# A change to a kernel

A Trainium2 kernel in raw Bass. Each change is traced through the code before it is run; then its result is given, and at the end why.

## The inputs

From the reference program:

~~~python
D_MODEL = 2048
BATCH = 1
SEQ = 512
DEPTH = 1
DEC_BATCH = 1
DEC_SEQ = 32
PAST_LEN = 256
CHUNK = 64
N_META = 16
MIX_WIDTH = D_MODEL
HEAD_DIM = 128
ATTN_WIDTH = MIX_WIDTH // 2
CONV_WIDTH = MIX_WIDTH - ATTN_WIDTH
N_HEADS = ATTN_WIDTH // HEAD_DIM
CONV_GROUP = 128
CONV_K = 3
D_FF = ((8 * D_MODEL // 3 + 255) // 256) * 256
IN_WIDTH = 3 * ATTN_WIDTH + 3 * CONV_WIDTH
SPLITS = [ATTN_WIDTH, 2 * ATTN_WIDTH, 3 * ATTN_WIDTH, 3 * ATTN_WIDTH + CONV_WIDTH, 3 * ATTN_WIDTH + 2 * CONV_WIDTH]
Q_BLOCK = 128
EPS = 1e-6
SB_SCALE = HEAD_DIM ** -0.5
kernel_name = "hymba_stickbreak_shortconv_stream_step"
_drawn_inputs = setup_inputs
def setup_inputs(seed: int = 0) -> dict:
    key = jax.random.key(seed)
    ks = jax.random.split(key, 20)
    f32 = jnp.float32
    def nrm(k, shape, scale):
        return jax.random.normal(k, shape, f32) * scale
    def gain(k, shape):
        return 1.0 + 0.05 * jax.random.normal(k, shape, f32)
    return {
        "x_prompt": nrm(ks[0], (BATCH, SEQ, D_MODEL), 1.0),
        "x_sample": nrm(ks[1], (DEC_BATCH, DEC_SEQ, D_MODEL), 1.0),
        "cache_k": nrm(ks[2], (DEPTH, DEC_BATCH, PAST_LEN, N_HEADS, HEAD_DIM), 1.0),
        "cache_v": nrm(ks[3], (DEPTH, DEC_BATCH, PAST_LEN, N_HEADS, HEAD_DIM), 1.0),
        "state_conv": nrm(ks[4], (DEPTH, DEC_BATCH, CONV_K - 1, CONV_WIDTH), 1.0),
        "meta": nrm(ks[5], (N_META, D_MODEL), 1.0),
        "w_in": nrm(ks[6], (DEPTH, D_MODEL, IN_WIDTH), D_MODEL ** -0.5),
        "w_out": nrm(ks[7], (DEPTH, MIX_WIDTH, D_MODEL), MIX_WIDTH ** -0.5),
        "conv_w": nrm(ks[8], (DEPTH, CONV_K, CONV_WIDTH), CONV_K ** -0.5),
        "g_pre_mix": gain(ks[9], (DEPTH, D_MODEL)),
        "g_post_mix": gain(ks[10], (DEPTH, D_MODEL)),
        "g_attn_out": gain(ks[11], (DEPTH, ATTN_WIDTH)),
        "g_conv_out": gain(ks[12], (DEPTH, CONV_WIDTH)),
        "g_pre_ffn": gain(ks[13], (DEPTH, D_MODEL)),
        "g_post_ffn": gain(ks[14], (DEPTH, D_MODEL)),
        "w_gate": nrm(ks[15], (DEPTH, D_MODEL, D_FF), D_MODEL ** -0.5),
        "w_up": nrm(ks[16], (DEPTH, D_MODEL, D_FF), D_MODEL ** -0.5),
        "w_down": nrm(ks[17], (DEPTH, D_FF, D_MODEL), D_FF ** -0.5),
    }
def setup_inputs(seed=0):
    import zlib
    import numpy as np
    out = dict(_drawn_inputs(seed))
    spreads = {}
    factors = {}
    for name, (base, spread) in spreads.items():
        noise = np.random.default_rng([zlib.crc32(name.encode()), seed]).standard_normal(out[name].shape)
        drawn = base * np.exp(spread * noise) if base else spread * noise
        out[name] = __import__('jax').numpy.asarray(drawn.astype(out[name].dtype))
    for name, factor in factors.items():
        out[name] = (out[name] * factor).astype(out[name].dtype)
    return out
~~~

## The kernel

This version passes the check below. Parts that the changes do not touch are left out, as marked.

~~~python
from contextlib import ExitStack
import concourse.bass as bass
from concourse import mybir
F32 = mybir.dt.float32
F32R = mybir.dt.float32r
ALU = mybir.AluOpType
ACT = mybir.ActivationFunctionType
P = 128
EPS = 1e-6
def build_layer(nc, x_prompt, x_sample, cache_k, cache_v, state_conv, meta, w_in, w_out, conv_w,
                g_pre_mix, g_post_mix, g_attn_out, g_conv_out, g_pre_ffn, g_post_ffn,
                w_gate, w_up, w_down,
                y_prompt, y_sample, new_k_prompt, new_v_prompt, new_conv_prompt,
                new_k_sample, new_v_sample, new_conv_sample, h_scratch):
    D = x_prompt.shape[2]
    SEQ = x_prompt.shape[1]
    NMETA = meta.shape[0]
    TP = NMETA + SEQ
    TS = x_sample.shape[1]
    T = TP + TS
    HALF = T // 2
    LATE = slice(NMETA, T)
    LHALF = (T - NMETA) // 2
    KC = D // P
    HEADS = cache_k.shape[3]
    GROUPS = conv_w.shape[2] // P
    PAST = cache_k.shape[2]
    DFF = w_gate.shape[2]
    TAIL = TP % P
    MAIN = TP - TAIL
    QB = MAIN // P
    SCALE = float(P) ** -0.5
    assert ((T - NMETA) % 4, QB, TAIL, TS, PAST, HEADS, GROUPS) == (0, 4, 16, 32, 2 * P, 8, 8)
    TK = 8
    LEAD = 3
    SLOTS = 4
    PAIR_T = 12
    FRONT = 4
    FRONT_T = 2 * FRONT
    IN_T = FRONT_T + PAIR_T * GROUPS // 2
    QKV_STEPS = 3 * HEADS // 2
    IN_STEPS = QKV_STEPS - FRONT // 2
    OUT_T = 4 * KC + 6
    CH_OUT = IN_T // 2
    T_OUT = IN_T
    T_FF = IN_T + OUT_T
    KH = KC // 2
    TH = (T - NMETA) // 2
# ... lines 49 to 52 left out
    B11, B21, T2, T3, T1, T4, B22 = range(7)
    IN_B11, IN_B12, IN_B21, IN_B22 = range(4)
    A11, A12, S2, S3, S1, A22, S4 = range(7)
# ... lines 56 to 61 left out
    BANK = 512
    queries_of = [TP - max(NMETA, j * P) for j in range(QB)]
    B1, B2 = BANK, 2 * BANK
    B3 = B2 + queries_of[2]
    ZW = B3 + queries_of[3]
    BC = B1 + queries_of[1]
    BNN = BC + 2 * TS
# ... lines 69 to 73 left out
    C_PREMIX, C_POSTMIX = 40, 56
    C_ATTN, C_CONV = 72, 80
    C_PREFFN, C_POSTFFN = 88, 104
    NCOL = 120
    with ExitStack() as ctx:
        slab = ctx.enter_context(nc.sbuf_tensor("slab", [P, 212736 // 4], F32))
        slab_at = nc.sbuf_base - 212736
        def sb_at(name, at, shape, dt=F32):
            return nc.alloc_sbuf_tensor_at(name, shape, dt, offset=slab_at + at)
        def sem(name):
            return ctx.enter_context(nc.semaphore(name))
        act_hi = sb_at("act_hi", 0, [P, KC, T], F32R)
        act_lo = sb_at("act_lo", 35840, [P, KC, T], F32R)
        wide = sb_at("wide", 137216, [P, KC * T])
        wide_c = wide[:, :].rearrange("p (c t) -> p c t", c=KC)
        misc = sb_at("misc", 173056, [P, KC * T])
# ... lines 90 to 95 left out
        rstd = sb_at("rstd", 208896, [P, T])
        buf_g = sb_at("buf_g", 114816, [P, T])
        buf_e = sb_at("buf_e", 117056, [P, T])
        ff_hi = sb_at("ff_hi", 119296, [P, 4, T], F32R)
        ff_lo = sb_at("ff_lo", 128256, [P, 4, T], F32R)
        ident = sb_at("ident", 211136, [P, P])
# ... lines 102 to 105 left out
        cols = sb_at("cols", 212160, [P, NCOL])
        eps = sb_at("eps", 212640, [P, 1])
        sq_sums = sb_at("sq_sums", 212672, [P, 2, QB + 1])
# ... lines 109 to 147 left out
        IN_S_AT = {S2: 173056, S3: 190976, S1: 137216, S4: 155136}
# ... lines 149 to 154 stand in the diff
        h2_sq = [sb_at(f"h2_sq{t}", (0, 52224)[t], [P, KC, TH]) for t in range(2)]
# ... lines 156 to 164 left out
        LASTC = KC - 4
# ... lines 166 to 172 left out
        ff_scr = [nc.dram_tensor(f"ff_{part}_scr", (P, 7, FF // 2, TH), F32, kind="Internal").ap()
                  for part in ("hi", "lo")]
        qkv_scr = nc.dram_tensor("qkv_scr", (P, QKV_STEPS, 2, T), F32, kind="Internal").ap()
        sp_hi, sp_lo = (ff[:, :, :].rearrange("p f t -> p (f t)")[:, 0:ZW] for ff in (ff_hi, ff_lo))
# ... lines 177 to 188 stand in the diff
        acc_late = [ps[:, 2 * s:2 * s + 2, 0:LHALF] for s in range(2)]
        def x_bank(c, j):
            n = P if j < QB else TAIL + TS
            return ps[:, 2 + 2 * (c % 3) + j // 3, (j % 3) * P:(j % 3) * P + n]
        bank_a, bank_b, bank_c, bank_d = (ps[:, 4 + j, :] for j in range(4))
# ... lines 194 to 204 left out
        x_ready = sem("x_ready")
# ... lines 206 to 212 stand in the diff
        ms_log = sem("ms_log")
        rstd_ready = sem("rstd_ready")
        w_loaded = [sem(f"w_loaded{j}") for j in range(2)]
# ... lines 216 to 219 left out
        in_done = sem("in_done")
# ... lines 221 to 230 stand in the diff
        chunk_done = sem("chunk_done")
# ... lines 232 to 266 left out
        bank_b_clear = sem("bank_b_clear")
# ... lines 268 to 289 left out
        in_loaded = panel_loaded + [second_loaded]
# ... lines 291 to 324 left out
        def known(x):
            return isinstance(x, int)
        def loads_of(phase, k):
            per, r, first = phase
            return r * (per // 2) + (first + k) // 2 + 1
# ... lines 330 to 341 left out
        def x_arrived(j, h):
            return (x_loaded[0][h], 16 * 3) if j < 2 else (x_loaded[1][h], 16 * 4)
        block = ctx.enter_context(nc.Block())
        WIDER = 8
# ... lines 346 to 351 stand in the diff
                return t2_raw[:, :, :].rearrange("p k n -> p (k n)")
            if out_tile(phase, k) >= WIDER and k % 4 >= 2:
                return raw_more[:, (k % 2) * TK * P:(k % 2 + 1) * TK * P]
            return w_raw[:, (k % 2) * TK * P:(k % 2 + 1) * TK * P]
        def raw_loaded(phase, k):
            o = out_tile(phase, k)
            if o >= WIDER:
# ... lines 359 to 366 stand in the diff
            act = (act_hi, act_lo)[part]
            if q in (B11, B21):
                return act[:, KH * q + k, 0:HALF]
# ... lines 370 to 387 left out
        def round_weights(phase, k):
            t = tile_no(phase, k)
            nc.scalar.wait_ge(*raw_loaded(phase, k))
            if FRONT_T <= t < FRONT_T + SLOTS:
                nc.scalar.wait_ge(in_done, last_in_slot(t % SLOTS) + 1)
            elif out_tile(phase, k) >= 4 * KC + SLOTS:
                nc.scalar.wait_ge(product_done, k - SLOTS + 1)
            elif not known(t) or t >= SLOTS:
                nc.scalar.wait_ge(*tile_used(phase, k - SLOTS))
            nc.scalar.copy(w_hi[:, k % SLOTS, :], raw_slot(phase, k)).then_inc(hi_ready, 1)
        def rest_of_weights(phase, k, engine=nc.vector):
            t = tile_no(phase, k)
            engine.wait_ge(hi_ready, t + 1)
            engine.tensor_tensor(w_lo[:, k % SLOTS, :], raw_slot(phase, k),
                                 w_hi[:, k % SLOTS, :].bitcast(F32), ALU.subtract).then_inc(lo_ready, 1)
        def multiply(slot, nk, width, col, x_hi, x_lo, x_at, out, ks, first, last):
            half = out.shape[2]
            token = T - 2 * half
            hi = w_hi[:, slot, :].rearrange("p (k n) -> p k n", k=nk)
            lo = w_lo[:, slot, :].rearrange("p (k n) -> p k n", k=nk)
# ... lines 408 to 430 left out
            return (i // 5, i % 5 + 2) if i < 5 * EARLY else divmod(i + PRE, 7)
# ... lines 432 to 438 stand in the diff
            if step == 1:
                return panels[half], panel_loaded[half], before + (2 - half) * 16
# ... lines 441 to 475 left out
        h_scr = h_scratch
# ... lines 477 to 480 left out
        def _(sp):
            xp = x_prompt[0]
            def load_x(h):
# ... lines 484 to 486 left out
                for j in range(1, QB):
                    sp.dma_start(x_tok[j][:, f], xp[j * P - NMETA:(j + 1) * P - NMETA, f])\
                      .then_inc(x_arrived(j, h)[0], 16)
                sp.dma_start(x_tok[QB][0:TAIL, f], xp[SEQ - TAIL:SEQ, f]).then_inc(x_arrived(QB, h)[0], 16)
                sp.dma_start(x_tok[QB][TAIL:TAIL + TS, f], x_sample[0][:, f]).then_inc(x_arrived(QB, h)[0], 16)
            def load(phase, k, src):
                t = tile_no(phase, k)
                o = out_tile(phase, k)
                if o == 4 * KC + 5:
                    sp.wait_ge(lo_ready, t - 3)
                    sp.wait_ge(ms_ready, 4)
                elif o >= WIDER + 4:
# ... lines 499 to 505 stand in the diff
            def load_groups(p):
                phase = (PAIR_T, p, FRONT_T)
                for k in range(PAIR_T):
# ... lines 509 to 512 left out
            phase0 = (FRONT_T, 0, 0)
            def load_first(k):
# ... lines 515 to 529 stand in the diff
                sp.dma_start(in_raw[:, b, :].rearrange("p (k n) -> p k n", k=TK),
                             w_in_v[:, TK * half:TK * (half + 1), at_col:at_col + P]).then_inc(in_loaded[b], 16)
            load_x(0)
# ... lines 533 to 562 stand in the diff
            def load_out(q):
# ... lines 564 to 569 left out
            sp.wait_ge(mixed, HEADS + GROUPS)
# ... lines 571 to 578 stand in the diff
                    c0 = 4 * (q - 2)
                    sp.dma_start(resid[:, c0:c0 + 4, :], h_scr[:, c0:c0 + 4, :]).then_inc(h_loaded, 16)
# ... lines 581 to 625 left out
        def _(pe):
# ... lines 627 to 649 left out
            for c in range(KC + 3):
# ... lines 651 to 665 left out
                if c >= 3:
                    k = c - 3
                    if k % TK == 0:
                        pe.wait_ge(lo_ready, k // TK + 1)
                    pe.wait_ge(x_ready, k + 1)
# ... lines 671 to 676 left out
            def input_sums():
                pe.wait_ge(diag_ready, 1)
# ... lines 679 to 685 stand in the diff
                pe.wait_ge(added_up, KC - 1)
                for part, x in enumerate((total, square)):
                    if part:
                        pe.wait_ge(made, KC)
# ... lines 690 to 692 left out
                mm.then_inc(ms_ready, 1)
# ... lines 694 to 712 left out
            def exponents(a):
# ... lines 714 to 722 left out
                def last_queries(i, n):
                    end = key_block_at[i] % BANK + queries_of[i]
# ... lines 725 to 764 left out
            def turn_main(src, done, copied, bank_free):
# ... lines 766 to 769 left out
                mm.then_inc(done, 1)
            def turn_ends(i):
                pe.wait_ge(v_copied, i + 1)
                for j, src in enumerate((vT, kT)):
                    turn(bank_d[0:TAIL, j * P:(j + 1) * P], src[:, MAIN:TP], P)
                    mm = turn(bank_d[0:TS, (2 + j) * P:(3 + j) * P], src[:, TP:T], P)
# ... lines 776 to 785 stand in the diff
                    if j == 0:
                        if q == B11:
# ... lines 788 to 796 stand in the diff
                        if q == B21:
                            pe.wait_ge(in_added, in_adds(j - 1, B21))
                        if q == T3:
                            pe.wait_ge(in_added, in_adds(j - 1, T4))
                    if q in (T2, T1, T4):
                        pe.wait_ge(in_copied, in_copies(j, {T2: B11, T1: T2, T4: T3}[q]))
                    if q == B22:
                        pe.wait_ge(in_added, in_adds(j, T1))
                    slot = i % SLOTS
                    hi, lo = (w[:, slot, :].rearrange("p (k n) -> p k n", k=KH) for w in (w_hi, w_lo))
# ... lines 807 to 845 left out
            def out_part(e, half, ks):
                t, n = e // KC, e % KC
                slot = (2 * e + half) % SLOTS
                hi, lo = (w[:, slot, :].rearrange("p (k n) -> p k n", k=TK) for w in (w_hi, w_lo))
# ... lines 850 to 858 left out
            def out_sums(t):
# ... lines 860 to 864 left out
                mm.then_inc(ms_ready, 1)
            pe.wait_ge(chunk_copied, CH_OUT)
            lag = 2
            for c in range(KC + lag):
                for e, k in ((0, c), (1, c - lag)):
                    if not 0 <= k < KC:
                        continue
                    if k % TK == 0:
                        pe.wait_ge(lo_ready, T_OUT + 2 * e + k // TK + 1)
# ... lines 874 to 880 stand in the diff
                    pe.wait_ge(out_copied, e - 3)
                if e == KC:
                    pe.wait_ge(mix_late, 4)
                for half in range(2):
                    pe.wait_ge(lo_ready, T_OUT + 2 * e + half + 1)
# ... lines 886 to 893 left out
            def pre_product(k):
# ... lines 895 to 898 left out
                hi, lo = (w[:, k % SLOTS, :].rearrange("p (k n) -> p k n", k=TK) for w in (w_hi, w_lo))
# ... lines 900 to 1038 left out
        def _(act):
# ... lines 1040 to 1058 left out
            def make_rstd(r):
                act.wait_ge(ms_ready, r + 1)
                if r:
                    out = rstd[:, tokens_of((r - 1) // 2)]
                    A(out, ps[:, 3 + r, 0:TH], ACT.Ln, scale=-1.0 / D, bias=eps[:, 0:1]).then_inc(ms_log, 1)
                else:
                    out = rstd[:, 0:T]
                    A(out[:, 0:MAIN], bank_a[:, 0:MAIN], ACT.Ln, scale=-1.0 / D, bias=eps[:, 0:1])
                    A(out[:, MAIN:T], bank_b[:, 0:T - MAIN], ACT.Ln, scale=-1.0 / D, bias=eps[:, 0:1])\
                        .then_inc(ms_log, 1)
                act.wait_ge(ms_log, r + 1)
                A(out, out, ACT.Exp, scale=-0.5).then_inc(rstd_ready, 1)
# ... lines 1071 to 1079 left out
            def soft_begin(a):
# ... lines 1081 to 1083 left out
                for bank, at_z, n in parts:
                    last = A(relu[:, at_z:at_z + n], bank[:, 0:n], ACT.Relu)
# ... lines 1086 to 1094 left out
            def weights_of(a):
                act.wait_ge(e_ready, a + 1)
                for bank, at_z, n in parts:
                    last = A(soft[:, at_z:at_z + n], bank[:, 0:n], ACT.Exp)
                last.then_inc(w_made, 1)
            def square_mix(src, n, ready):
# ... lines 1101 to 1105 left out
                A(sq_hi, buf_e[:, NMETA:TP], ACT.Copy).then_inc(sq_hi_ready, 1)
            def square_row(src, out, made, added_up, c):
# ... lines 1108 to 1111 left out
                A(out, src, ACT.Square).then_inc(made, 1)
            for at_col, rows in ((C_STATE, state_conv[0, 0]), (C_CONVW, conv_w[0]),
                                 (C_PREMIX, g_pre_mix), (C_POSTMIX, g_post_mix),
                                 (C_ATTN, g_attn_out), (C_CONV, g_conv_out),
# ... lines 1116 to 1162 stand in the diff
                    nc.scalar.wait_ge(*tile_used((FRONT_T, 0, 0), FRONT_T - SLOTS + i))
# ... lines 1164 to 1176 stand in the diff
            def in_finish(j):
                s = j + FRONT // 2
                in_copy(j, B22, "a", 0, 1)
                act.wait_ge(in_copied, in_copies(j, B22))
                act.wait_ge(in_added, in_adds(j, T4))
                act.dma_start(qkv_scr[:, s, :, :], in_out[:, s % 2, :, :]).then_inc(in_stored[s % 2], 16)
# ... lines 1183 to 1207 stand in the diff
                if j:
# ... lines 1209 to 1211 left out
                s = j + FRONT // 2
                act.wait_ge(in_stored[s % 2], 16 * (s // 2))
                in_copy(j, B11, "a", 0, 0)
# ... lines 1215 to 1225 stand in the diff
            load_cache(kc_v, 0, kc_tok, kc_loaded)
# ... lines 1227 to 1487 left out
        def _(dve):
            V = nc.vector
            def column(at_col):
                return cols[:, bass.ds(at_col, 1)] if not known(at_col) else cols[:, at_col:at_col + 1]
# ... lines 1492 to 1534 left out
            def conv(g):
                dve.wait_ge(u_ends, g + 1)
                taps = [column(g + C_CONVW + GROUPS * j) for j in range(3)]
                for j in range(3):
                    if j:
                        dve.wait_ge(conv_step, 4 * g + j)
                    for to, n, at_u in ((0, SEQ, NMETA), (SEQ, TS, TP + 2)):
                        x = uext[:, at_u + j:at_u + j + n]
                        if j == 0:
                            last = V.tensor_scalar(y_conv[:, to:to + n], x, taps[0], None, ALU.mult)
                        else:
                            last = V.scalar_tensor_tensor(out=y_conv[:, to:to + n], in0=x, scalar=taps[j],
                                                          in1=y_conv[:, to:to + n], op0=ALU.mult, op1=ALU.add)
                    last.then_inc(conv_step, 1)
                dve.wait_ge(conv_step, 4 * g + 3)
                V.tensor_tensor(y_conv[:, :], y_conv[:, :], bT[:, LATE], ALU.mult).then_inc(conv_step, 1)
            def conv_input(no, par, g):
# ... lines 1552 to 1556 left out
                V.tensor_tensor(uext[:, 4 + TP:4 + T], acc[par][:, 1, TP - HALF:HALF], cT[:, TP:T],
                                ALU.mult).then_inc(chunk_copied, 1)
# ... lines 1559 to 1561 left out
                V.tensor_copy(ulast[:, 0:2, bass.ds(g, 1)], uext[:, TP:2 + TP].unsqueeze(2))
# ... lines 1563 to 1574 stand in the diff
            V.tensor_copy(cols[:, :], bank_d[:, 0:NCOL]).then_inc(cols_ready, 1)
# ... lines 1576 to 1598 stand in the diff
                V.tensor_copy(in_halves(in_out[:, c // 2, c % 2, :]), acc[c % 2]).then_inc(chunk_copied, 1)
            def in_tile_rest(i):
                dve.wait_ge(in_hi, i + 1)
                V.tensor_tensor(w_lo[:, i % SLOTS, :], in_raw_tile(i % 7), w_hi[:, i % SLOTS, :].bitcast(F32),
                                ALU.subtract).then_inc(in_lo, 1)
            def in_combine(j, q):
# ... lines 1605 to 1657 stand in the diff
                in_tile_rest(7 * j + T3)
                in_combine(j, T4)
                in_tile_rest(7 * j + T1)
# ... lines 1661 to 1663 left out
                if more:
                    in_tile_rest(7 * (j + 1) + B11)
                    in_combine(j + 1, T1)
                in_add(j, T1, "a", 1, 1)
                if more:
# ... lines 1669 to 1682 stand in the diff
                for s in range(6):
                    rest_of_weights((PAIR_T, p, FRONT_T), 6 * u + s + LEAD)
# ... lines 1685 to 1719 left out
            def mix_rest(c):
# ... lines 1721 to 1723 left out
                V.tensor_tensor(mx_lo[0][:, (c + 1) % KC, :], wide_c[:, c, tokens_of(0)], mx_hi[0][:, c, :].bitcast(F32),
                                ALU.subtract).then_inc(mix_split[1], 1)
            def mix_rest_late(g):
                dve.wait_ge(mix_hi, KC + g + 1)
                for c, n in ((4 * g, 4),) if g < 3 else ((12, 3), (15, 1)):
                    at = (c + 1) % KC
# ... lines 1730 to 1737 stand in the diff
                if c == 9:
                    rest_of_squares(HEADS + GROUPS - 1)
            rest_of_weights((4, 0, T_OUT), LEAD + 1)
# ... lines 1741 to 1743 left out
            V.tensor_copy(relu[0:4 * GROUPS, 0:P], bank_a[0:4 * GROUPS, 0:P]).then_inc(ulast_copied, 1)
            def scale_mix(t, g):
                if g == 0:
                    dve.wait_ge(rstd_ready, 2 + 2 * t)
# ... lines 1748 to 1760 left out
            def normalize(t, c0, n):
                for c in range(c0, c0 + n):
                    x = resid[:, c, tokens_of(t)]
                    last = V.scalar_tensor_tensor(out=x, in0=x, scalar=column(c + C_PREFFN), in1=rstd[:, tokens_of(t)],
# ... lines 1765 to 2014 left out
        def add_square(pool, total, square, made, added_up, c):
            pool.wait_ge(made, c + 1)
            if c == 0:
                ins = nc.gpsimd.tensor_copy(total, square)
            else:
                pool.wait_ge(added_up, c)
                ins = nc.gpsimd.tensor_tensor(total, total, square, ALU.add)
            ins.then_inc(added_up, 1)
        @block.gpsimd
        def _(pool):
            G = nc.gpsimd
            G.memset(neg1, -1.0).then_inc(const_ready, 1)
            G.memset(ident[:, :], 0.0).then_inc(pool_step, 1)
            pool.wait_ge(pool_step, 1)
            G.affine_select(out=ident[:, :], in_=ident[:, :], compare_op=ALU.not_equal, fill=1.0, base=0,
                            pattern=[[-1, P]], channel_multiplier=1).then_inc(const_ready, 1)
# ... lines 2031 to 2047 stand in the diff
                    x = buf[0:n, at_z:at_z + n]
                    last = G.affine_select(out=x, in_=x, compare_op=ALU.is_gt, fill=0.0, base=first,
                                           pattern=[[1, n]], channel_multiplier=-1)
                last.then_inc(ready, 1)
# ... lines 2052 to 2054 left out
            for c in range(TK):
                pool.wait_ge(mix_hi, c + 1)
                G.tensor_tensor(mx_lo[0][:, c + 1, :], wide_c[:, c, tokens_of(0)], mx_hi[0][:, c, :].bitcast(F32),
                                ALU.subtract).then_inc(mix_split[0], 1)
            for t in range(2):
                for c in range(KC - 1):
                    total, square = buf_g[:, tokens_of(t)], squares[c % 2][:, t * TH:(t + 1) * TH]
                    pool.wait_ge(sq_made, KC * t + c + 1)
                    if c == 0:
                        ins = G.tensor_copy(total, square)
                    else:
                        pool.wait_ge(sq_added, (KC - 1) * t + c)
                        ins = G.tensor_tensor(total, total, square, ALU.add)
# ... lines 2068 to 2095 left out
~~~

## The check

Each version is built for the chip and then run in the instruction-level simulator with its race detector on. The run must end, and the outputs must be finite and agree with the reference within bounds. A version can fail by a data race, a semaphore race, a deadlock, NaN or inf, wrong values, a read of memory that it has not written, or a refusal by the build. The simulator fills memory that was never written with NaN and refuses most reads of bytes that still belong to an earlier tile. The race detector takes semaphore waits and drains, with what follows from them, as order. Queue order serves between TensorE's matmuls and transposes, except in the row-tile case below; on another engine it does not order a compute instruction's write after an earlier compute instruction's read, whatever the distance. It also counts as data races, when nothing orders them, two engines on one PSUM bank and 32-partition quadrant, reads included; two matmuls from different row tiles of one tiling mode into one bank and quadrant; and two Pool instructions in which different Q7 cores both read or both write the same 16 partitions, the cores being counted from each operand's start partition. A wait on an engine's compute instruction covers its earlier compute instructions. Most reads of SBUF or PSUM bytes last written under another tensor's name are refused, padding included.

## Change 1, to the kernel above

~~~diff
--- before.py
+++ after.py
@@ -149,6 +149,7 @@
         in_s = {x: sb_at(f"in_s{x}", at, [P, 2, KH, HALF], F32R) for x, at in IN_S_AT.items()}
         in_s_raw = {x: sb_at(f"in_s_raw{x}", at + 8960, [P, KH, HALF]) for x, at in IN_S_AT.items()}
         in_a22 = sb_at("in_a22", IN_S_AT[S1], [P, KH, HALF])
+        in_a11 = in_s_raw[S4]
         in_raw = sb_at("in_raw", 104448, [P, 4, TK * P])
         in_t2 = sb_at("in_t2", 120832, [P, TK * P])
         in_out = sb_at("in_out", 124928, [P, 2, 2, T])
@@ -177,12 +178,20 @@
         sq_hi = ff_hi[:, :, :].rearrange("p f t -> p (f t)")[:, ZW + P:ZW + P + SEQ]
         sq_lo = ff_lo[:, :, :].rearrange("p f t -> p (f t)")[:, ZW:ZW + SEQ]
         x_tok = [wide[:, j * D:(j + 1) * D] for j in range(QB)] + [misc[:, 0:D]]
-        RING = 8
-        end = D + RING * T
-        h_ring = misc[:, D:end].rearrange("p (s t) -> p s t", s=RING)
+        H_NEAR = 12
+        end = D + H_NEAR * T
+        h_near = misc[:, D:end].rearrange("p (s t) -> p s t", s=H_NEAR)
+        h_more = sb_at("h_more", 120832, [P, KC - H_NEAR, T])
         col_rows = wide[0:NCOL, QB * D:QB * D + P]
-        squares_out = misc[:, end:end + D].rearrange("p (s n) -> p s n", s=2)
-        assert end + D <= KC * T
+        assert end <= KC * T
+        def h_turn(c):
+            return h_near[:, c, :] if c < H_NEAR else h_more[:, c - H_NEAR, :]
+        XQ = 4
+        XQ_N = D // XQ
+        SQUARES = XQ * (QB + 1)
+        x_again = sb_at("x_again", 133888, [P, XQ_N])
+        diag = sb_at("diag", 133888, [P, T])
+        sq_acc = rstd[:, 0:SQUARES].rearrange("p (h j) -> p h j", h=XQ)
         squares = [buf_e[:, LATE], w_raw[:, RAW:RAW + T - NMETA]]
         ps = ctx.enter_context(nc.psum_tensor("ps", [P, 8, 512], F32))
         acc = [ps[:, 2 * s:2 * s + 2, 0:HALF] for s in range(2)]
@@ -206,7 +215,8 @@
         x_squared = sem("x_squared")
         x_summed = sem("x_summed")
         diag_ready = sem("diag_ready")
-        h_stored = [sem(f"h_stored{j}") for j in range(RING)]
+        h_stored = sem("h_stored")
+        x_reloaded = sem("x_reloaded")
         sq_made = sem("sq_made")
         sq_added = sem("sq_added")
         ms_ready = sem("ms_ready")
@@ -221,10 +231,9 @@
         in_copied = sem("in_copied")
         in_added = sem("in_added")
         in_stored = [sem(f"in_stored{j}") for j in range(2)]
-        a_loaded = [sem(f"a_loaded{j}") for j in range(2)]
-        in_s_scaled = sem("in_s_scaled")
         in_s_made = sem("in_s_made")
-        in_s3_made = sem("in_s3_made")
+        in_s_hi = sem("in_s_hi")
+        in_s_lo = sem("in_s_lo")
         hi_ready = sem("hi_ready")
         lo_ready = sem("lo_ready")
         first_used = sem("first_used")
@@ -346,6 +355,8 @@
         def out_tile(phase, k):
             return 4 * phase[1] + k if phase[0] == 4 else -1
         def raw_slot(phase, k):
+            if phase[0] == FRONT_T:
+                return in_raw[:, k % 4, :]
             if out_tile(phase, k) == 4 * KC + 5:
                 return last_early[:, :]
             if out_tile(phase, k) == 4 * KC + 4:
@@ -359,8 +370,17 @@
                 in_place = (o - WIDER) // 4 + 1
                 if k % 4 >= 2:
                     return out_loaded[k % 2], 16 * in_place
-                return w_loaded[k % 2], 16 * (loads_of((4, WIDER // 4, T_OUT), k % 2 - 2) + in_place)
-            return w_loaded[k % 2], 16 * loads_of(phase, k)
+                return w_loaded[k % 2], 16 * (loads_of((4, WIDER // 4, T_OUT), k % 2 - 2) - FRONT_T // 2 + in_place)
+            if phase[0] == FRONT_T:
+                return in_loaded[k % 4], 16 * (k // 4 + 1)
+            return w_loaded[k % 2], 16 * (loads_of(phase, k) - FRONT_T // 2)
+        def in_arrived(j, b):
+            return in_loaded[b], 16 * (FRONT_T // 4 + j + 1)
+        SUMS_STEP = (SQUARES + 2) // 3
+        assert SUMS_STEP + 1 < IN_STEPS
+        def x_reloads(k):
+            j = k % (QB + 1)
+            return 16 * (sum(2 if i % (QB + 1) in (0, QB) else 1 for i in range(k + 1)))
         def last_in_slot(slot):
             return max(i for i in range(7 * IN_STEPS - SLOTS, 7 * IN_STEPS) if i % SLOTS == slot)
         def in_x(q, part, k):
@@ -432,7 +452,7 @@
         def tokens_of(t):
             return slice(NMETA + t * TH, NMETA + (t + 1) * TH)
         def panel_of(step, half):
-            before = 16 * IN_STEPS
+            before = 16 * (FRONT_T // 4 + IN_STEPS)
             if step == 0:
                 return ((panels[0], panel_loaded[0], before + 16) if half == 0
                         else (second_panel, second_loaded, before + 16))
@@ -499,7 +519,10 @@
                     sp.wait_ge(lo_ready, t - 3)
                 elif o >= WIDER + 2:
                     sp.wait_ge(norm_summed, HEADS + GROUPS)
-                elif not known(t) or t >= 2:
+                elif t < FRONT_T:
+                    if t >= 4:
+                        sp.wait_ge(lo_ready, t - 3)
+                else:
                     sp.wait_ge(lo_ready, t - 1)
                 dst = raw_slot(phase, k).rearrange("p (k n) -> p k n", k=src.shape[-2])
                 sp.dma_start(dst, src).then_inc(raw_loaded(phase, k)[0], 16)
@@ -515,15 +538,24 @@
                 c, half = k // 2, k % 2
                 at_col = HEAD_COLS[c // 2] + c % 2 * P
                 load(phase0, k, w_in_v[:, TK * half:TK * (half + 1), at_col:at_col + P])
-            def load_block(x, c0, t, done):
-                sp.dma_start(x[:, :, :], h_scr[:, c0:c0 + KH, t * HALF:(t + 1) * HALF]).then_inc(done, 16)
+            def load_x_again(k):
+                part, j = k // (QB + 1), k % (QB + 1)
+                f = slice(part * XQ_N, (part + 1) * XQ_N)
+                if k:
+                    sp.wait_ge(x_squared, k)
+                if j == 0:
+                    sp.dma_start(x_again[0:NMETA, :], meta[:, f]).then_inc(x_reloaded, 16)
+                    sp.dma_start(x_again[NMETA:P, :], xp[0:P - NMETA, f]).then_inc(x_reloaded, 16)
+                elif j < QB:
+                    sp.dma_start(x_again[:, :], xp[j * P - NMETA:(j + 1) * P - NMETA, f]).then_inc(x_reloaded, 16)
+                else:
+                    sp.dma_start(x_again[0:TAIL, :], xp[SEQ - TAIL:SEQ, f]).then_inc(x_reloaded, 16)
+                    sp.dma_start(x_again[TAIL:TAIL + TS, :], x_sample[0][:, f]).then_inc(x_reloaded, 16)
             def load_in_tile(j, b):
                 if j:
                     sp.wait_ge(in_lo, 7 * (j - 1) + {IN_B11: T1, IN_B12: T3, IN_B21: T4, IN_B22: B22}[b] + 1)
-                elif b in (IN_B11, IN_B12):
-                    sp.wait_ge(lo_ready, FRONT_T - 1 + b)
                 else:
-                    sp.wait_ge(ms_ready, 1)
+                    sp.wait_ge(lo_ready, FRONT_T - 3 + b)
                 s = j + FRONT // 2
                 half, n = {IN_B11: (0, 0), IN_B12: (0, 1), IN_B21: (1, 0), IN_B22: (1, 1)}[b]
                 at_col = HEAD_COLS[s % 3] + (2 * (s // 3) + n) * P
@@ -533,30 +565,21 @@
             load_first(0)
             load_x(1)
             load_x(2)
-            load_first(1)
+            for k in range(1, 4):
+                load_first(k)
             for j in range(QB + 1):
                 sp.wait_ge(*x_arrived(j, 2))
             for c in range(KC):
-                if c in (8, 12):
-                    load_first(c // 4)
                 sp.wait_ge(h_left, c + 1)
                 sp.wait_ge(h_right, c + 1)
-                sp.dma_start(h_scr[:, c, :], h_ring[:, c % RING, :]).then_inc(h_stored[c % RING], 16)
-            for k in range(4, 6):
-                load_first(k)
-            for j in range(RING):
-                sp.wait_ge(h_stored[j], 16 * (KC // RING))
-            sp.wait_ge(x_ready, KC)
-            sp.wait_ge(x_squared, 2 * (QB + 1))
-            load_block(in_s_raw[S1], 0, 1, a_loaded[0])
-            load_block(in_s_raw[S2], 0, 0, a_loaded[0])
-            load_block(in_a22, KH, 1, a_loaded[1])
-            load_block(in_s_raw[S4], KH, 0, a_loaded[1])
-            for k in range(6, FRONT_T):
+                sp.dma_start(h_scr[:, c, :], h_turn(c)).then_inc(h_stored, 16)
+            for k in range(4, FRONT_T):
                 load_first(k)
             for j in range(IN_STEPS):
-                for b in ((IN_B12, IN_B11, IN_B21, IN_B22) if j else (IN_B11, IN_B12, IN_B21, IN_B22)):
+                for m, b in enumerate((IN_B12, IN_B11, IN_B21, IN_B22) if j else (IN_B11, IN_B12, IN_B21, IN_B22)):
                     load_in_tile(j, b)
+                    if j and m < 3 and 3 * (j - 1) + m < SQUARES:
+                        load_x_again(3 * (j - 1) + m)
             sp.wait_ge(in_lo, 7 * (IN_STEPS - 1) + T1 + 1)
             for p in range(GROUPS // 2):
                 load_groups(p)
@@ -571,8 +594,7 @@
             sp.wait_ge(conv_stored, 32)
             sp.wait_ge(k_stored, 48 * HEADS)
             sp.wait_ge(v_stored, 48 * HEADS)
-            for j in range(RING):
-                sp.wait_ge(h_stored[j], 16 * (KC // RING))
+            sp.wait_ge(h_stored, 16 * KC)
             for q in range(2, KC):
                 load_out(q)
                 if q < 6:
@@ -679,7 +701,7 @@
                 for j in range(QB + 1):
                     n = P if j < QB else TAIL + TS
                     mm = nc.tensor.matmul((bank_a, bank_b)[j // 4][:, j % 4 * P:j % 4 * P + n], neg1[0:n, :],
-                                          buf_e[0:n, j * P:j * P + n], start=j % 4 == 0, stop=True,
+                                          diag[0:n, j * P:j * P + n], start=j % 4 == 0, stop=True,
                                           skip_group_check=True)
                 mm.then_inc(ms_ready, 1)
             def row_sums(added_up, made, total, square):
@@ -776,10 +798,11 @@
                 mm.then_inc(ends_turned, 1)
             def front_chunk(c, points):
                 chunk((FRONT_T, 0, 0), 2 * c, c, points)
-            front_chunk(1, [input_sums] + [lambda: None] * 3)
-            for c in range(2, FRONT):
+            for c in range(1, FRONT):
                 front_chunk(c, [lambda: None] * 4)
             for j in range(IN_STEPS):
+                if j == SUMS_STEP + 1:
+                    input_sums()
                 for q in range(7):
                     i = 7 * j + q
                     pe.wait_ge(in_lo, i + 1)
@@ -788,9 +811,8 @@
                             pe.wait_ge(chunk_copied, FRONT - 1)
                         if q == T3:
                             pe.wait_ge(chunk_copied, FRONT)
-                            pe.wait_ge(in_s3_made, 2)
-                        if q in (T2, T1, B22):
-                            pe.wait_ge(in_s_made, {T2: 4, T1: 5, B22: 6}[q])
+                        if q in (T2, T3, T1, B22):
+                            pe.wait_ge(in_s_lo, {T2: 1, T3: 2, T1: 3, B22: 4}[q])
                     else:
                         if q == B11 and j >= 2:
                             pe.wait_ge(in_copied, in_copies(j - 2, B22))
@@ -874,7 +896,7 @@
                     if e == 0:
                         pe.wait_ge(*mix_chunk(c))
                     out_part(e, k // TK, [k % TK])
-                if c == 6:
+                if c == 10:
                     last_norm_and_rows()
             for e in range(2, 2 * KC):
                 if e >= 4:
@@ -1116,47 +1138,31 @@
                                  (C_PREFFN, g_pre_ffn), (C_POSTFFN, g_post_ffn)):
                 rows = rows.rearrange("a (g p) -> (a g) p", p=P)
                 act.dma_start(col_rows[at_col:at_col + rows.shape[0], :], rows).then_inc(cols_loaded, 16)
-            def square_x(h, j):
+            def square_x(k):
+                part, j = k // (QB + 1), k % (QB + 1)
                 n = P if j < QB else TAIL + TS
-                k = (QB + 1) * h + j
-                for part in ((0, 1), (2,))[h]:
-                    act.wait_ge(*x_arrived(j, part))
-                if k >= 2:
-                    act.wait_ge(x_squared, k - 1)
-                A(squares_out[0:n, k % 2, :],
-                  x_tok[j][0:n, h * D // 2:(h + 1) * D // 2], ACT.Square,
-                  accum_out=sq_sums[0:n, h, j:j + 1]).then_inc(x_squared, 1)
+                act.wait_ge(x_reloaded, x_reloads(k))
+                A(x_again[0:n, :], x_again[0:n, :], ACT.Square,
+                  accum_out=sq_acc[0:n, part, j:j + 1]).then_inc(x_squared, 1)
             act.wait_ge(const_ready, 4)
-            A(rstd[:, 0:1], eps[:, 0:1], ACT.Copy)
+            A(sq_sums[:, 1, 0:1], eps[:, 0:1], ACT.Copy)
             def copy_right(c):
                 act.wait_ge(x_turned, c + 1)
-                if c >= RING:
-                    act.wait_ge(h_stored[c % RING], 16 * (c // RING))
-                    act.wait_ge(x_ready, c - RING + 1)
-                A(h_ring[:, c % RING, 3 * P:T], ps[:, 3 + 2 * (c % 3), 0:T - 3 * P], ACT.Copy)\
+                A(h_turn(c)[:, 3 * P:T], ps[:, 3 + 2 * (c % 3), 0:T - 3 * P], ACT.Copy)\
                     .then_inc(h_right, 1)
             copy_right(0)
             round_weights((FRONT_T, 0, 0), 0)
             for c in range(KC):
-                s = c % RING
                 if c + 1 < KC:
                     copy_right(c + 1)
                 if c == 0:
                     act.wait_ge(cols_ready, 1)
                 act.wait_ge(h_left, c + 1)
                 act.wait_ge(h_right, c + 1)
-                A(act_hi[:, c, :], h_ring[:, s, :], ACT.Copy, scale=cols[:, C_PREMIX + c:C_PREMIX + c + 1])\
+                A(act_hi[:, c, :], h_turn(c), ACT.Copy, scale=cols[:, C_PREMIX + c:C_PREMIX + c + 1])\
                     .then_inc(x_hi_ready, 1)
-                if c % 2:
-                    square_x(c // 2 // (QB + 1), c // 2 % (QB + 1))
-                if c in (6, 12):
-                    round_weights((FRONT_T, 0, 0), c // 6)
-            for j in range(KC // 2 - QB - 1, QB + 1):
-                square_x(1, j)
-            def scale_block(x, c0):
-                for k in range(KH):
-                    last = A(x[:, k, :], x[:, k, :], ACT.Copy, scale=cols[:, C_PREMIX + c0 + k:C_PREMIX + c0 + k + 1])
-                last.then_inc(in_s_scaled, 1)
+                if c in (6, 11, 13):
+                    round_weights((FRONT_T, 0, 0), {6: 1, 11: 2, 13: 3}[c])
             def in_tile_high(i):
                 j, q = i // 7, i % 7
                 if i < SLOTS:
@@ -1164,13 +1170,13 @@
                 else:
                     act.wait_ge(in_done, i - SLOTS + 1)
                 if q in (B11, B21):
-                    act.wait_ge(in_loaded[IN_B11 if q == B11 else IN_B21], 16 * (j + 1))
+                    act.wait_ge(*in_arrived(j, IN_B11 if q == B11 else IN_B21))
                 elif q != B22:
                     act.wait_ge(in_t_made, 4 * j + {T1: 1, T2: 2, T3: 3, T4: 4}[q])
                 nc.scalar.copy(w_hi[:, i % SLOTS, :], in_raw_tile(q)).then_inc(in_hi, 1)
-            def in_s_high(x, *ready):
-                act.wait_ge(*ready)
-                nc.scalar.copy(in_s[x][:, 0, :, :], in_s_raw[x][:, :, :]).then_inc(in_s_scaled, 1)
+            def in_s_high(x, made):
+                act.wait_ge(in_s_made, made)
+                nc.scalar.copy(in_s[x][:, 0, :, :], in_s_raw[x][:, :, :]).then_inc(in_s_hi, 1)
             def in_copy(j, q, letter, t, n):
                 act.wait_ge(in_done, 7 * j + q + 1)
                 A(out_quarter(j, t, n), in_bank(j, letter), ACT.Copy).then_inc(in_copied, 1)
@@ -1183,25 +1189,17 @@
             def store_front(s):
                 act.wait_ge(chunk_copied, 2 * s + 2)
                 act.dma_start(qkv_scr[:, s, :, :], in_out[:, s % 2, :, :]).then_inc(in_stored[s % 2], 16)
-            for t in range(LEAD, 6):
+            for t in range(4, 7):
                 round_weights((FRONT_T, 0, 0), t)
-            make_rstd(0)
-            act.wait_ge(a_loaded[0], 32)
-            scale_block(in_s_raw[S1], 0)
-            scale_block(in_s_raw[S2], 0)
-            round_weights((FRONT_T, 0, 0), 6)
-            act.wait_ge(a_loaded[1], 32)
-            scale_block(in_a22, KH)
-            scale_block(in_s_raw[S4], KH)
+            in_s_high(S2, 6)
+            in_s_high(S3, 4)
             round_weights((FRONT_T, 0, 0), 7)
+            in_tile_high(B11)
+            in_s_high(S1, 5)
+            in_s_high(S4, 8)
             store_front(0)
-            in_tile_high(B11)
-            in_s_high(S2, in_s_made, 2)
             in_tile_high(B21)
-            in_s_high(S3, in_s3_made, 1)
             in_tile_high(T2)
-            in_s_high(S1, in_s_made, 1)
-            in_s_high(S4, in_s_made, 3)
             for j in range(IN_STEPS):
                 more = j + 1 < IN_STEPS
                 in_tile_high(7 * j + T3)
@@ -1215,11 +1213,19 @@
                 in_tile_high(7 * j + T1)
                 in_tile_high(7 * j + T4)
                 in_copy(j, T2, "a", 1, 0)
+                if 3 * j < SQUARES:
+                    square_x(3 * j)
                 in_tile_high(7 * j + B22)
                 in_copy(j, T3, "b", 1, 1)
+                if 3 * j + 1 < SQUARES:
+                    square_x(3 * j + 1)
                 if more:
                     for q in (B11, B21, T2):
                         in_tile_high(7 * (j + 1) + q)
+                if 3 * j + 2 < SQUARES:
+                    square_x(3 * j + 2)
+                if j == SUMS_STEP:
+                    make_rstd(0)
             for j in range(2):
                 act.wait_ge(in_stored[j], 16)
             load_qkv(0)
@@ -1563,12 +1569,11 @@
                 V.tensor_copy(ulast[:, 2:4, bass.ds(g, 1)], uext[:, 2 + T:4 + T].unsqueeze(2))\
                     .then_inc(u_ends, 1)
             V.memset(eps[:, :], EPS)
+            V.memset(sq_acc, 0.0)
             V.memset(sq_sums[:, :, :], 0.0).then_inc(const_ready, 1)
             def copy_left(c):
                 dve.wait_ge(x_turned, c + 1)
-                if c >= RING:
-                    dve.wait_ge(h_stored[c % RING], 16 * (c // RING))
-                V.tensor_copy(h_ring[:, c % RING, 0:3 * P], ps[:, 2 + 2 * (c % 3), 0:3 * P])\
+                V.tensor_copy(h_turn(c)[:, 0:3 * P], ps[:, 2 + 2 * (c % 3), 0:3 * P])\
                     .then_inc(h_left, 1)
             copy_left(0)
             dve.wait_ge(cols_turned, 1)
@@ -1576,23 +1581,26 @@
             rest_of_weights((FRONT_T, 0, 0), 0)
             dve.wait_ge(cols_ready, 1)
             for c in range(KC):
-                s = c % RING
                 if c + 1 < KC:
                     copy_left(c + 1)
                 dve.wait_ge(x_hi_ready, c + 1)
-                V.scalar_tensor_tensor(out=act_lo[:, c, :], in0=h_ring[:, s, :], scalar=column(C_PREMIX + c),
+                V.scalar_tensor_tensor(out=act_lo[:, c, :], in0=h_turn(c), scalar=column(C_PREMIX + c),
                                        in1=act_hi[:, c, :].bitcast(F32), op0=ALU.mult,
                                        op1=ALU.subtract).then_inc(x_ready, 1)
-            dve.wait_ge(lo_ready, LEAD)
+                if c in (6, 11, 13):
+                    rest_of_weights((FRONT_T, 0, 0), {6: 1, 11: 2, 13: 3}[c])
             def diagonals():
-                dve.wait_ge(x_squared, 2 * (QB + 1))
-                V.tensor_tensor(sq_sums[:, 0, :], sq_sums[:, 0, :], sq_sums[:, 1, :], ALU.add)\
+                dve.wait_ge(x_squared, SQUARES)
+                V.tensor_tensor(sq_acc[:, 0:2, :], sq_acc[:, 0:2, :], sq_acc[:, 2:4, :], ALU.add)\
                     .then_inc(x_summed, 1)
                 dve.wait_ge(x_summed, 1)
+                V.tensor_tensor(sq_acc[:, 0, :], sq_acc[:, 0, :], sq_acc[:, 1, :], ALU.add)\
+                    .then_inc(x_summed, 1)
+                dve.wait_ge(x_summed, 2)
                 for j in range(QB + 1):
                     n = P if j < QB else TAIL + TS
-                    ins = V.tensor_scalar(buf_e[0:n, j * P:j * P + n], ident[0:n, 0:n],
-                                          sq_sums[0:n, 0, j:j + 1], None, ALU.mult)
+                    ins = V.tensor_scalar(diag[0:n, j * P:j * P + n], ident[0:n, 0:n],
+                                          sq_acc[0:n, 0, j:j + 1], None, ALU.mult)
                 ins.then_inc(diag_ready, 1)
             def copy_front(c):
                 dve.wait_ge(chunk_done, c + 1)
@@ -1605,53 +1613,59 @@
                 b11, b12, b21, b22 = (in_raw[:, b, :] for b in (IN_B11, IN_B12, IN_B21, IN_B22))
                 t2 = in_t2[:, :]
                 if q == T1:
-                    dve.wait_ge(in_loaded[IN_B11], 16 * (j + 1))
-                    dve.wait_ge(in_loaded[IN_B12], 16 * (j + 1))
+                    dve.wait_ge(*in_arrived(j, IN_B11))
+                    dve.wait_ge(*in_arrived(j, IN_B12))
                 if q == T2:
-                    dve.wait_ge(in_loaded[IN_B22], 16 * (j + 1))
+                    dve.wait_ge(*in_arrived(j, IN_B22))
                     dve.wait_ge(in_t_made, 4 * j + 1)
                 if q == T4:
                     dve.wait_ge(in_t_made, 4 * j + 2)
                 out, x, y = {T1: (b11, b12, b11), T2: (t2, b22, b11), T3: (b12, b22, b12), T4: (b21, b21, t2)}[q]
                 V.tensor_tensor(out, x, y, ALU.subtract).then_inc(in_t_made, 1)
             def in_s_rest(x, n):
-                dve.wait_ge(in_s_scaled, 4 + n)
+                dve.wait_ge(in_s_hi, n)
                 V.tensor_tensor(in_s[x][:, 1, :, :], in_s_raw[x][:, :, :], in_s[x][:, 0, :, :].bitcast(F32),
-                                ALU.subtract).then_inc(in_s_made, 1)
+                                ALU.subtract).then_inc(in_s_lo, 1)
+            def in_block(out, c0, t):
+                tokens = slice(t * HALF, (t + 1) * HALF)
+                hi, lo = (act[:, c0:c0 + KH, tokens].bitcast(F32) for act in (act_hi, act_lo))
+                V.tensor_tensor(out[:, :, :], hi, lo, ALU.add).then_inc(in_s_made, 1)
+            def in_sum(out, x, y, op, made):
+                dve.wait_ge(in_s_made, made)
+                V.tensor_tensor(out[:, :, :], x[:, :, :], y[:, :, :], op).then_inc(in_s_made, 1)
             def in_add(j, q, letter, t, n):
                 dve.wait_ge(in_done, 7 * j + q + 1)
                 dve.wait_ge(in_copied, in_copies(j, {B21: B11, T1: T3, T4: T2}[q]))
                 out = out_quarter(j, t, n)
                 V.tensor_tensor(out, in_bank(j, letter), out, ALU.add).then_inc(in_added, 1)
-            rest_of_weights((FRONT_T, 0, 0), 3)
-            diagonals()
+            dve.wait_ge(x_ready, KC)
+            in_block(in_s_raw[S1], 0, 1)
             rest_of_weights((FRONT_T, 0, 0), 4)
+            in_block(in_a22, KH, 1)
+            in_block(in_a11, 0, 0)
+            rest_of_weights((FRONT_T, 0, 0), 5)
+            dve.wait_ge(h_stored, 16 * KC)
             copy_front(0)
-            rest_of_weights((FRONT_T, 0, 0), 5)
+            in_sum(in_s_raw[S3], in_a11, in_s_raw[S1], ALU.subtract, 3)
+            in_sum(in_s_raw[S1], in_s_raw[S1], in_a22, ALU.add, 4)
+            in_sum(in_s_raw[S2], in_s_raw[S1], in_a11, ALU.subtract, 5)
             rest_of_weights((FRONT_T, 0, 0), 6)
+            dve.wait_ge(in_s_made, 6)
+            in_block(in_s_raw[S4], KH, 0)
+            in_s_rest(S2, 1)
             copy_front(1)
-            dve.wait_ge(rstd_ready, 1)
-            V.memset(bank_b[:, BNN - B1:BANK], 0.0).then_inc(bank_b_clear, 1)
+            in_s_rest(S3, 2)
             rest_of_weights((FRONT_T, 0, 0), 7)
-            a21, a11, a12 = (in_s_raw[x][:, :, :] for x in (S1, S2, S4))
-            dve.wait_ge(in_s_scaled, 3)
-            dve.wait_ge(in_s3_made, 1)
-            V.tensor_tensor(a21, a21, in_a22[:, :, :], ALU.add).then_inc(in_s_made, 1)
-            dve.wait_ge(in_s_made, 1)
-            V.tensor_tensor(a11, a21, a11, ALU.subtract).then_inc(in_s_made, 1)
-            dve.wait_ge(in_s_made, 2)
-            dve.wait_ge(in_s_scaled, 4)
-            V.tensor_tensor(a12, a12, a11, ALU.subtract).then_inc(in_s_made, 1)
-            copy_front(2)
+            in_sum(in_s_raw[S4], in_s_raw[S4], in_s_raw[S2], ALU.subtract, 7)
             in_tile_rest(B11)
             in_combine(0, T1)
-            in_s_rest(S2, 1)
             in_combine(0, T2)
+            copy_front(2)
             in_tile_rest(B21)
             in_combine(0, T3)
+            in_s_rest(S1, 3)
             in_tile_rest(T2)
             copy_front(3)
-            in_s_rest(S1, 3)
             in_s_rest(S4, 4)
             for j in range(IN_STEPS):
                 more = j + 1 < IN_STEPS
@@ -1669,14 +1683,19 @@
                     in_combine(j + 1, T2)
                     in_tile_rest(7 * (j + 1) + B21)
                 in_add(j, T4, "b", 1, 0)
+                if j == SUMS_STEP:
+                    diagonals()
                 if more:
                     in_combine(j + 1, T3)
                     in_tile_rest(7 * (j + 1) + T2)
+            dve.wait_ge(rstd_ready, 1)
+            V.memset(bank_b[:, BNN - B1:BANK], 0.0).then_inc(bank_b_clear, 1)
             scale_qkv(0)
             V.memset(uext[:, 0:2], 0.0)
+            rest_of_weights((PAIR_T, 0, FRONT_T), 0)
             dve.wait_ge(kc_turned, 1)
             V.tensor_copy(kcT, bank_d[:, 0:2 * P]).then_inc(kc_copied, 1)
-            for k in range(LEAD):
+            for k in range(1, LEAD):
                 rest_of_weights((PAIR_T, 0, FRONT_T), k)
             def unit(p, u, i):
                 no = FRONT + 3 * i
@@ -1730,8 +1749,8 @@
                     last = V.tensor_tensor(mx_lo[1][:, at:at + n, :], wide_c[:, c:c + n, tokens_of(1)],
                                            mx_hi[1][:, c:c + n, :].bitcast(F32), ALU.subtract)
                 last.then_inc(mix_late, 1)
+            conv(GROUPS - 1)
             mix_head(HEADS - 1)
-            conv(GROUPS - 1)
             rest_of_weights((4, 0, T_OUT), LEAD)
             for c in range(TK, KC - 1):
                 mix_rest(c)
@@ -2031,17 +2050,7 @@
             pool.wait_ge(const_ready, 3)
             G.affine_select(out=tri_r[:, :], in_=neg1, compare_op=ALU.is_ge, fill=0.0, base=0,
                             pattern=[[-1, P]], channel_multiplier=1).then_inc(const_ready, 1)
-            for k in range(1, LEAD):
-                pool.wait_ge(lo_ready, k)
-                rest_of_weights((FRONT_T, 0, 0), k, nc.gpsimd)
-            pool.wait_ge(in_s_scaled, 2)
-            G.tensor_tensor(in_s_raw[S3][:, :, :], in_s_raw[S2][:, :, :], in_s_raw[S1][:, :, :], ALU.subtract)\
-                .then_inc(in_s3_made, 1)
-            pool.wait_ge(in_s_scaled, 4 + 2)
-            G.tensor_tensor(in_s[S3][:, 1, :, :], in_s_raw[S3][:, :, :], in_s[S3][:, 0, :, :].bitcast(F32),
-                            ALU.subtract).then_inc(in_s3_made, 1)
             def mask(buf, made, ready, heads):
-                pool.wait_ge(x_squared, 2 * (QB + 1))
                 pool.wait_ge(made, heads)
                 for at_z, n, first in ((0, P, NMETA), (B1, P, 0), (B3, P, 0), (B2, P, 0), (BTT, TAIL, 0),
                                        (BNN, TS, 0)):
~~~

### Trace

1. Hunks in order.
   - `in_a11` becomes a second Python name for `in_s_raw[S4]`.
   - `h_ring` (8 slots) becomes `h_near` (12 in misc) plus `h_more` (4 at 120832). `x_again` and `diag` sit at 133888, and `sq_acc` in `rstd`.
   - `h_stored` becomes one semaphore. `x_reloaded`, `in_s_hi` and `in_s_lo` are new; `a_loaded`, `in_s_scaled` and `in_s3_made` go.
   - Front weight tiles move from `w_raw` to `in_raw[:, k % 4]`, counted on `in_loaded`. `panel_of` and `raw_loaded` are recounted.
   - SP stores all h slots without reuse, drops `load_block`, and reloads x in 20 pieces.
   - PE delays `input_sums` to j = 8, waits on `in_s_lo`, and moves one norm call from c == 6 to c == 10.
   - ACT squares x from `x_again` and splits the S blocks at new places among the weight tiles.
   - DVE rebuilds A blocks from `act_hi + act_lo`, forms the sums and rests, and runs `diagonals` at j = 7. `conv` and `mix_head` swap.
   - Pool loses two front rests, the S3 work and a wait in `mask`.

2. Front tile counts. T = 16 + 512 + 32 = 560, HALF = 280, KH = 8, FRONT_T = 8, IN_STEPS = 12 - 2 = 10. Tile k waits for `16 * (k // 4 + 1)`, so each of the four semaphores gets 32 from the front. Then `in_arrived(j, b)` waits for 16 * (2 + j + 1), which is 48 at j = 0 and 192 at j = 9. `before` = 16 * 12 = 192 matches. Tile 4 reuses slot 0 under `sp.wait_ge(lo_ready, t - 3)` = 1, and `load_in_tile(0, b)` waits for 5 + b, which is the rest of tile 4 + b in slot b. Closed.

3. Do the new h slots collide with anything? `h_near` ends at word 2048 + 12 * 560 = 8768, within 8960. `h_more` takes 120832 to 129792, over `in_t2` (120832 to 124928) and the start of `in_out` (124928 to 133888). Before `copy_front(0)` writes `in_out`, DVE passes `dve.wait_ge(x_ready, KC)` and `dve.wait_ge(h_stored, 16 * KC)`. The first covers the ACT and DVE readers through `x_hi_ready`; the second is the full total of 16 DMAs, which no partial completion can meet. `in_t2` is written later still. Closed by those two waits.

4. Addresses of the S blocks. `in_s[x]` is [P, 2, 8, 280], 17920 bytes, and its second half starts 8 * 280 * 4 = 8960 bytes in. `in_s_raw[x]` is at `at + 8960`. So `in_s_raw[x]` and `in_s[x][:, 1]` are exactly the same bytes under two tensor names: for S2, 182016 to 190976. `in_a22` lies on the first half of S1. `in_a11` is the same tensor as `in_s_raw[S4]`, so no name changes there.

5. First writes over x. `in_block(in_s_raw[S1], 0, 1)` writes 146176 to 155136 in `wide`, where `x_tok` was. PE's turns precede `x_turned`, then the copies, then `x_ready` 16, which DVE has awaited. ACT no longer squares `x_tok`. The S3 and S2 raw blocks lie over `h_near` and are written after the `h_stored` wait. Closed.

6. Count of `in_s_made`: S1 raw 1, a22 2, a11 3, S3 4, S1 sum 5, S2 6, a12 into S4 raw 7, S4 sum 8. The formulas are S3 = a11 - a21, S1 = a21 + a22, S2 = S1 - a11, S4 = a12 - S2, as before. The S1 overwrite waits for 4, after S3's read of it; a12 overwrites a11 after `dve.wait_ge(in_s_made, 6)`. These counts are right.

7. Is S2 raw still there when S4 needs it? DVE issues, in this order:
   - `in_block(in_s_raw[S4], KH, 0)`
   - `in_s_rest(S2, 1)`
   - `copy_front(1)`
   - `in_s_rest(S3, 2)`
   - `rest_of_weights((FRONT_T, 0, 0), 7)`
   - `in_sum(in_s_raw[S4], in_s_raw[S4], in_s_raw[S2], ALU.subtract, 7)`

   `in_s_rest(S2, 1)` writes `in_s[x][:, 1, :, :]`, which by step 4 is the storage of `in_s_raw[S2]`. After it the bytes hold S2 minus its rounded part, under the name `in_s2`. The S4 sum then reads them as `in_s_raw2`. In the old order all three sums came before `in_s_rest(S2, 1)`, so this read never followed that write.

8. Could the read still be early enough? Three DVE instructions stand between it and the write, and its wait for 7 is met by `in_block`, before the rest is issued. No wait between them names `in_s_lo`. `hi_ready` 8 comes from ACT's `round_weights` of tile 7, which needs load 7 (`lo_ready` 4) and the use of tile 3; neither depends on `in_s_rest(S2)`. So no semaphore orders this read after that write. The Trainium skill's VectorE page says that an adjacent read-after-write may be stale but that one intervening DVE op removes it, so the remainder is what is read. That is a read of bytes last written under another tensor's name, which the check refuses. Were it allowed, S4 would become a12 minus a tiny remainder, and every product with S4 would be wrong.

9. Does the run reach that point? ACT `in_s_high(S2, 6)` needs DVE through S2, which needs `chunk_done` 1 and the h stores; SP stores h before front tiles 4 to 7. `rest_of_weights` 6 needs tile 2 used, that is chunk 1, which needs tiles 2 and 3, split at c = 11 and 13. Tile 7 needs tile 3 used and `lo_ready` 4. No cycle: the S4 sum is reached.

10. Later parts, briefly. `SUMS_STEP` = 22 // 3 = 7. Piece 0 loads at SP step j = 1 and is squared at ACT j = 0, behind loads that do not need it; the last, 19, is loaded at SP j = 7 and squared at ACT j = 6. `load_x_again(k)` waits for `x_squared` k before it reuses the buffer. `diag` overlays `x_again` after `x_squared` 20. The banks behind `in_bank`, which matter to `input_sums` at j = 8, are left out.

11. Weighing. The counts, the aliases of `h_more` and the reloads hold. The S4 sum's read of `in_s_raw[S2]` after `in_s_rest(S2, 1)` fails on every schedule that keeps DVE order, well before any output. The forecast is a refused read of bytes that now belong to another tensor. The same pair reported as an unordered read-after-write is second, and wrong values third.

Verdict before the run: it reads memory that it has not written, or goes out of bounds (chance of passing: 4 in 100).

### Result

The version failed with a data race.

~~~text
RaceCondition: Single-core race (core 0)
READ(in_s_raw2_100) without proper synchronization with prior op WRITE(in_s2_96) which is DVE instruction #52, but this READ is only synchronized with DVE instructions through #51.
Prior Instruction I-24315 : DVE TensorTensor wait:S[in_s_hi]>=1 out=[dt.float32r@in_s2_96_set+2240:[[4480, 128], [1, 2240]]] in=[dt.float32@in_s_raw2_100_set:[[2240, 128], [1, 2240]], dt.float32@in_s2_96_set:[[4480, 128], [1, 2240]]] op=AluOpType.subtract  update:S[in_s_lo]++1
Current Instruction I-24323 : DVE TensorTensor wait:S[in_s_made]>=7 out=[dt.float32@in_s_raw6_103_set:[[2240, 128], [1, 2240]]] in=[dt.float32@in_s_raw6_103_set:[[2240, 128], [1, 2240]], dt.float32@in_s_raw2_100_set:[[2240, 128], [1, 2240]]] op=AluOpType.subtract  update:S[in_s_made]++1
~~~

## Trying a fix

Step 7 found it: READ(in_s_raw2_100), waiting for in_s_made 7, follows DVE instruction #52, the WRITE(in_s2_96) that increments in_s_lo, while synchronization reaches only #51. The sum must precede that remainder, which in this patch then waits for in_s_made 8; a wait alone would preserve the wrong operand.

~~~diff
--- before.py
+++ after.py
@@ -1653,9 +1653,10 @@
             dve.wait_ge(in_s_made, 6)
             in_block(in_s_raw[S4], KH, 0)
+            in_sum(in_s_raw[S4], in_s_raw[S4], in_s_raw[S2], ALU.subtract, 7)
+            dve.wait_ge(in_s_made, 8)
             in_s_rest(S2, 1)
             copy_front(1)
             in_s_rest(S3, 2)
             rest_of_weights((FRONT_T, 0, 0), 7)
-            in_sum(in_s_raw[S4], in_s_raw[S4], in_s_raw[S2], ALU.subtract, 7)
             in_tile_rest(B11)
             in_combine(0, T1)
~~~

The S4 sum now reads S2 while its raw values stand. Its increment brings in_s_made to 8, and the wait orders the remainder's overwrite after that read. Counts and the in_s_lo order stay the same; ACT needs no later DVE work for in_s_high(S2, 6), so no cycle appears. The main risk is a second fault in unprinted code, especially input_sums on bank_a and bank_b at j = 8, or the swapped conv. Chance of passing: 66 in 100.

The patched version passed the check.

The run confirms that the sum before the remainder removes the race and that nothing hidden fails the check; a chip was not tried. The patch cures the fault: S4 is formed from intact S2. The run does not prove the added `dve.wait_ge(in_s_made, 8)` necessary. It gives up only the S4 sum's later place and keeps the rest of the change.

## Why change 1 failed

Outside TensorE the check takes order from semaphore waits and drains, with what follows from them, so the number of DVE instructions between a write and a read does not count. Before the change, `a12` was formed ahead of `in_s_rest(S2, 1)`, so no read of raw S2 followed its overwrite. A chip would be harmed: by the VectorE page the intervening ops make the remainder the value read, and S4 would be wrong (not run).

The trace in hindsight. Steps 4 to 7 found the right pair. The wrong turn is in step 8. It established that "no semaphore orders this read after that write", which is the check's definition of a data race, and then set that aside in favour of the refused read. The VectorE page's remark on one intervening op concerns the values that a chip reads and gives the checker no order.

Step 11 then ranked the refused read under another tensor's name first and the unordered pair second, with nothing to show that the name rule is met before the race. The simulator reported the race; whether the name rule would also have refused the read was not run. The check's text and step 8's finding were enough to call the pair a race beforehand, though not to say which of the two would be reported. In the patched version the S4 sum reads raw S2, so the wrong values that the trace ranked third do not arise from it either.

To carry over. When a change reorders instructions on buffers that share bytes under two names, check that each reader of the old values still comes before the in-place overwrite, that waits or drains, directly or by what follows from them, order it after the last writer of those values, and that they order the overwrite after the read. An unordered DVE read after a DVE write of the same bytes is a race to this checker, even where intervening instructions make the chip's value predictable.
